# A change to a kernel

A Trainium2 kernel in raw Bass. Each change is traced through the code before it is run; then its result is given, and at the end why.

## The inputs

From the reference program:

~~~python
D_MODEL = 1024
BATCH = 1
SEQ = 512
DEPTH = 1
CHUNK = 64
POOL_WIDTH = D_MODEL // 2
POOL_GROUPS = 4
POOL_GROUP_DIM = POOL_WIDTH // POOL_GROUPS
POOL_WINDOWS = (2, 4, 8, 16)
CONV_WIDTH = D_MODEL // 2
CONV_K = 31
D_FF = 4 * D_MODEL
IN_COLS = POOL_WIDTH + 2 * CONV_WIDTH + 2 * D_MODEL
EPS = 1e-6
NSA_HEADS = 8
NSA_KV_GROUPS = 2
NSA_HPG = NSA_HEADS // NSA_KV_GROUPS
NSA_HEAD_DIM = 64
N_NSA_BRANCH = 3
CMP_LEN = 32
CMP_STRIDE = 16
CMP_HIDDEN = 128
SLC_LEN = 64
SLC_TOPK = 16
WINDOW = 512
Q_BLOCK = 128
FORCE_SCORE = 1.0e4
GLA_HEADS = 4
GLA_DK = 64
GLA_DV = 128
GLA_GATE_RANK = 16
GLA_GATE_TAU = 16.0
GLA_CHUNK = 64
ROPE_THETA = 500000.0
ROPE_DIM = NSA_HEAD_DIM // 4
D_FF_2 = (8 * D_MODEL + 3 * 256 - 1) // (3 * 256) * 256
NEG_INF = -1e30
NSA_Q_COLS = NSA_HEADS * NSA_HEAD_DIM
NSA_KV_COLS = N_NSA_BRANCH * 2 * NSA_KV_GROUPS * NSA_HEAD_DIM
NSA_GATE_COLS = NSA_HEADS * N_NSA_BRANCH
GLA_QK_COLS = GLA_HEADS * GLA_DK
GLA_V_COLS = GLA_HEADS * GLA_DV
def setup_inputs(seed=0):
    out = dict(first_inputs(seed))
    for name, value in second_inputs(seed + 1).items():
        if name != "x":
            out[name + "_2"] = value
    return out
def setup_inputs(seed=0):
    import zlib
    import numpy as np
    out = dict(_drawn_inputs(seed))
    spreads = {}
    factors = {'conv_b': 2.851,
     'conv_ln_b': 5.95,
     'norm_mix_2': 6.48,
     'cmp_pe_k_2': 8.0,
     'cmp_pe_v_2': 38.038,
     'cmp_k_w1_2': 3.97,
     'cmp_k_w2_2': 4.038,
     'gla_gate_b_2': 5.708,
     'gla_norm_2': 8.0,
     'norm_ffn_2': 17.057}
    for name, (base, spread) in spreads.items():
        noise = np.random.default_rng([zlib.crc32(name.encode()), seed]).standard_normal(out[name].shape)
        drawn = base * np.exp(spread * noise) if base else spread * noise
        out[name] = jnp.asarray(drawn.astype(out[name].dtype))
    for name, factor in factors.items():
        out[name] = (out[name] * factor).astype(out[name].dtype)
    return out
~~~

## The kernel

This version passes the check below. Parts that the changes do not touch are left out, as marked.

~~~python
import itertools
import numpy as np
import concourse.bass as bass
from concourse import mybir
from contextlib import ExitStack
P = 128
T = 512
D = 1024
KT = D // P
TT = T // P
POOL_G = 4
CONV_K = 31
# ... lines 13 to 17 left out
N_CMP = 31
GLA_H, GLA_DK, GLA_DV = 4, 64, 128
# ... lines 20 to 24 left out
ROWS = [("norm_mix_pre", 8), ("pool_scale", 4), ("conv_b", 4), ("conv_ln_g", 4), ("conv_ln_b", 4),
# ... lines 26 to 28 left out
ROW0 = {}
_at = 0
for _name, _n in ROWS:
    ROW0[_name] = _at
    _at += _n
N_ROWS = _at
class Count:
    def __init__(self, sem):
        self.sem, self.n, self.extra = sem, 0, 0
    def inc(self, ins):
        self.n += 1
        ins.then_inc(self.sem, 1)
    def wait(self, eng, back=0):
        eng.wait_ge(self.sem, self.n - back + self.extra)
# ... lines 43 to 78 left out
def build(nc, a, out):
    f32, f32r, bf16 = mybir.dt.float32, mybir.dt.float32r, mybir.dt.bfloat16
    ALU, ACT, AX = mybir.AluOpType, mybir.ActivationFunctionType, mybir.AxisListType
    ADD, SUB, MUL, MAX = ALU.add, ALU.subtract, ALU.mult, ALU.max
    def at(name, shape, dt, kb):
        return nc.alloc_sbuf_tensor_at(name, [P] + shape, dt, offset=16512 + int(kb * KB))
    def f(ap):
        return ap.bitcast(f32)
    XT = at("x_T", [KT, T], f32, 0)
    HHI, HLO = at("h_hi", [KT, T], f32r, 16), at("h_lo", [KT, T], f32r, 32)
# ... lines 89 to 92 left out
    CB = 96
    IDENT = at("ident", [P], f32, CB)
    INV = {n: at(f"inv{n}", [P], f32, CB + 0.5 * (1 + j)) for j, n in enumerate((1024, 512, 128))}
    PV, CW = at("param_cols", [P], f32, CB + 2), at("conv_cols", [P], f32, CB + 2.5)
# ... lines 97 to 110 left out
    R1 = 119.5
# ... lines 112 to 140 left out
    G = [nc.alloc_psum_tensor(f"gemm{i}", [P, T], f32) for i in range(4)]
    M = [nc.alloc_psum_tensor(f"misc{i}", [P, T], f32) for i in range(4)]
    ctx = ExitStack()
    sems = {}
    def S(name):
        if name not in sems:
            sems[name] = ctx.enter_context(nc.semaphore(name))
        return sems[name]
    raw_ready = [S(f"raw_ready{i}") for i in range(RING)]
    evac = [S(f"evacuated{i}") for i in range(4)]
    PH, s_at, b_at = {}, 0, 0
# ... lines 152 to 156 left out
        PH[name] = (s_at, n, b_at, bps)
        s_at, b_at = s_at + n, b_at + n * bps
    N_SLABS = s_at
    BLOCKS_BEFORE = []
    for s0, n, b0, bps in PH.values():
# ... lines 162 to 171 left out
    def evac_at(m, i=0, per=0):
        return evac[m % 4], m // 4 + 2 + i * (per // 4)
    EARLY = {PH["up0"][0] + 1: 0, PH["up0"][0] + 2: 1, PH["small"][0]: 2}
    EARLY_RAW, EARLY_HI, EARLY_LO = UPRAW + [SMRAW], UPHI + [SMHI], UPLO + [SMLO]
    RING_SLABS = [s for s in range(N_SLABS) if s not in EARLY]
    SLOT = {s: r % RING for r, s in enumerate(RING_SLABS)}
    PREV = {s: RING_SLABS[r - RING] for r, s in enumerate(RING_SLABS) if r >= RING}
    def raw_of(s):
        return EARLY_RAW[EARLY[s]] if s in EARLY else RAW[SLOT[s]]
    def hi_of(s):
        return EARLY_HI[EARLY[s]] if s in EARLY else WHI[SLOT[s]]
    def lo_of(s):
        return EARLY_LO[EARLY[s]] if s in EARLY else WLO[SLOT[s]]
    def part(t, s):
        if s == PH["small"][0]:
            return t[:, :, 0:P]
        return t[:, 0:6, :] if s >= PH["fdown2"][0] else t[:]
    def col(name, j=0, h=False):
        return PV[:, ROW0[name] + j:ROW0[name] + j + 1]
# ... lines 191 to 199 left out
    W1 = [at(f"cmp_w1_{i}", [16, P], f32, R1 + 8 * i) for i in range(2)]
    A = at("gla_attn", [GLA_H, T], f32, R1 + 16)
    OSB = at("gla_out", [GLA_H, T], f32, R1 + 16)
    RG = at("gla_gate", [GLA_H, T], f32, R1 + 24)
    QG, KG = at("q_gla", [2, T], f32, R1 + 32), at("k_gla", [2, T], f32, R1 + 36)
    VG = at("v_gla", [TT, GLA_H, GLA_DV], f32, R1 + 40)
    CUM, SMALL = at("log_decay", [2, T], f32, R1 + 48), at("lr_and_gates", [T], f32, R1 + 52)
    LEVM = at("level_masks", [LEVELS + 1, P], mybir.dt.uint8, R1 + 54)
    LEV32 = at("level_masks32", [LEVELS + 1, P], f32, R1 + 55)
# ... lines 209 to 215 stand in the diff
    KTOK = at("k_tokens", [TT, GLA_H * GLA_DK], f32, SB + 4)
    VS = [at(f"v_stage{i}", [T], f32, SB + 10 + 2 * i) for i in range(2)]
    QR, QT = at("q_raw", [4, T], f32, R1 + 66), at("q_rope", [4, T], f32, R1 + 32)
    KR, VT = at("k_rope", [2, T], f32, R1 + 74), at("v_tokens", [2, TT, P], f32, R1 + 78)
# ... lines 220 to 232 stand in the diff
    MXC, SMC, FC = (at(n, [TT * HEADS], f32, R1 + 86 + 0.125 * j) for j, n in enumerate(("cmp_max", "cmp_sum", "cmp_factor")))
    NG = [at(f"neg_max{i}", [2], f32, R1 + 86.625 + 0.0625 * i) for i in range(2)]
    SUM = [at(f"row_sum{i}", [2], f32, R1 + 86.75 + 0.0625 * i) for i in range(2)]
    FS = [at(f"o_factor{i}", [2], f32, R1 + 86.5 + 0.0625 * i) for i in range(2)]
    OAHI, OALO = at("oa_hi", [4, T], f32r, R1 + 66), at("oa_lo", [4, T], f32r, R1 + 56)
    FG = [at(f"ffn_now{i}", [T], f32, R1 + 82 + 2 * i) for i in range(2)]
    OTK = at("out_tokens", [TT, D], f32, R1)
    XG = at("x_gained", [KT, T], f32, R1 + 16)
    ROOT_TOK, RSTD_TOK = at("out_root", [TT], f32, SB + 12), at("out_rstd", [TT], f32, SB + 12.5)
    OUT_BANKS = M[0:3] + [G[(PH["fdown2"][2] + k) % 4] for k in (7, 4, 5, 6)] + M[0:1]
    X_BANKS = G + M[1:4] + [G[2]]
    X_ORDER = (2, 0, 1, 3, 4, 5, 6, 7)
    read = [S(f"misc_read{i}") for i in range(4)]
    STEPS = 8 * TT
    SCORE = [M[0:2], G[2:4]]
# ... lines 248 to 255 left out
    def _(sp):
        for t in range(TT):
            sp.dma_start(XTOK[:, t, :], a["x"][0, t * P:(t + 1) * P, :]).then_inc(S(f"x_loaded{t}"), 16)
        def load(s, pieces):
            assert len(pieces) == PIECES[s]
            if s in EARLY:
                if s == PH["small"][0]:
                    sp.wait_ge(S("fhi_ready"), 4 * KT)
                else:
                    sp.wait_ge(S("block_full"), PH["wo"][2])
# ... lines 266 to 268 left out
            if s in PREV:
                sp.wait_ge(S("lo_done"), PREV[s] + 1)
# ... lines 271 to 306 left out
        s0 = PH["small"][0]
# ... lines 308 to 318 left out
        s0 = PH["merge_b"][0]
# ... lines 320 to 323 left out
        s0 = PH["branch2"][0]
# ... lines 325 to 350 left out
    def _(pe):
        def gemm(s, m, kts, col0, hi, lo, ready=None):
            pe.wait_ge(evac[m % 4], m // 4 + 1)
            bank, first = G[m % 4], True
            for n, kt in enumerate(kts):
                if ready:
                    ready(n)
                for w, x in ((hi_of, hi), (hi_of, lo), (lo_of, hi)):
                    last = n == len(kts) - 1 and w is lo_of
                    mm = nc.tensor.matmul(bank[:], w(s)[:, kt, col0:col0 + P], x(n), start=first, stop=last)
                    first = False
# ... lines 362 to 442 left out
        def half_depth(name, j, hi, lo, first=0, count=4):
# ... lines 444 to 514 left out
        misc = [Count(x) for x in read]
        def take(b):
            if misc[b].n or misc[b].extra:
                misc[b].wait(pe)
            misc[b].n += 1
            return M[b]
        hlo = H2
        s0, _, m0, _ = PH["small"]
# ... lines 523 to 525 left out
        def first_in():
# ... lines 527 to 540 left out
            for n, (s, c0, m) in enumerate(blocks):
# ... lines 542 to 546 left out
                mm.then_inc(S("block_full"), 1)
        first_in()
        pe.wait_ge(*evac_at(m0))
# ... lines 550 to 553 left out
        for j in range(2):
            nc.tensor.matmul(take(2 + j)[:], W2G[0:16, j * P:(j + 1) * P], SMALL[0:16, :], start=True, stop=True).then_inc(S("decay_in"), 1)
        slab(s0 + 2, h(UHI), h(ULO))
        slab(s0 + 3, h(HHI), h(HLO), ready=h_ready(hlo))
        def to_tokens(src, bank, sem):
# ... lines 559 to 561 left out
        def v_head(hd):
            pe.wait_ge(*evac_at(BLOCKS_BEFORE[s0 + 3] + hd))
# ... lines 564 to 571 left out
        def level(l):
# ... lines 573 to 576 left out
            for j in range(2):
                banks = take(2 * j), take(2 * j + 1)
                for c in range(TT):
                    cs = slice(c * P, (c + 1) * P)
                    for q in range(2):
                        rows = slice(GLA_DK * q, GLA_DK * q + GLA_DK)
# ... lines 583 to 585 left out
        def half(j, b):
            s = s0 + j
            m = BLOCKS_BEFORE[s] + b
            if b == 0:
                pe.wait_ge(S("lo_done"), s + 1)
            gemm(s, m, range(KT), P * b, h(HHI), h(HLO))
        def v_branch(i):
            pe.wait_ge(*evac_at(BLOCKS_BEFORE[s0 + 7] + 3 + 2 * i))
            to_tokens(VS[i], take(0), "vb_T")
        def gate_block(x):
            half(12 + x // 2, x % 2)
# ... lines 597 to 609 left out
        misc[0].wait(pe)
        misc[1].wait(pe)
        for j in range(2):
            bank = take(2 + j)
            for c in range(3):
                for q in range(2):
                    hd = 2 * j + q
                    mm = nc.tensor.matmul(bank[q * 64:q * 64 + 64, c * P:(c + 1) * P], KTOK[:, c, hd * 64:hd * 64 + 64],
# ... lines 618 to 620 left out
        misc[2].wait(pe)
        misc[3].wait(pe)
        pe.wait_ge(S("ql_ready"), 2 * LEVELS + 2)
        for j in range(2):
            banks = take(2 * j), take(2 * j + 1)
            for c in range(TT):
                cs = slice(c * P, (c + 1) * P)
# ... lines 628 to 635 left out
        gate_block(0)
        gate_block(1)
        for hd in range(GLA_H):
            pe.wait_ge(S("gla_sq_ready"), hd + 1)
            bank = take(0) if hd == 0 else bank
            nc.tensor.matmul(bank[32 * hd:32 * hd + 32, :], INV[128][:, 0:32], SQH[hd], start=True, stop=True).then_inc(S("gla_mean"), 1)
        gate_block(2)
        pe.wait_ge(S("gla_rstd"), 1)
        for hd in range(GLA_H):
            nc.tensor.matmul(take((hd + 1) % 4)[:], ONE32[32 * hd:32 * hd + 32, :], RS4[32 * hd:32 * hd + 32, :],
                             start=True, stop=True).then_inc(S("gla_rstd_full"), 1)
        gate_block(3)
        pe.wait_ge(*evac_at(BLOCKS_BEFORE[s0 + 11] + 1))
        for n in range(6):
            x = KR[:, n, :] if n < 2 else QR[:, n - 2, :]
# ... lines 651 to 678 stand in the diff
        for g in range(2):
            nc.tensor.matmul(banks[g][:].rearrange("p (t h n) -> p t h n", h=4, n=32), IDENTB[:],
                             CMPMB[:].unsqueeze(2).broadcast_to([P, TT, 4, 32]), start=True, stop=False)
        for t in range(TT):
            for q in range(4):
                o = P * t + 32 * q
                for g in range(2):
                    mm = nc.tensor.matmul(banks[g][:, o:o + N_CMP], QR[64 * g:64 * g + 64, q, t * P:(t + 1) * P],
# ... lines 687 to 692 stand in the diff
            bank = take(t // 2) if t % 2 == 0 else bank
            for g in range(2):
                mm = nc.tensor.transpose(bank[:, (2 * (t % 2) + g) * P:(2 * (t % 2) + g + 1) * P],
                                         PC[:].rearrange("p t h n -> p t (h n)")[:, t, P * g:P * (g + 1)], IDENT[:])
            mm.then_inc(S("probs_T_full"), 1)
        sM, _, mM, _ = PH["merge_a"]
        def gate_matmuls(first, last):
            for x in range(first, last):
                bl, kt, n = x // 24, x % 24 // 3, x % 3
                m, s = mM + bl, sM + bl // 2
                if x % 48 == 0:
                    pe.wait_ge(S("lo_done"), s + 1)
                if x % 24 == 0:
                    if bl < 2:
                        for b in range(mM - 4, mM):
                            if b % 4 == bl:
                                pe.wait_ge(*evac_at(b))
                    else:
                        pe.wait_ge(*evac_at(m - 2))
                w, y = ((hi_of, HHI), (hi_of, HLO), (lo_of, HHI))[n]
                mm = nc.tensor.matmul(G[bl % 2][:], w(s)[:, kt, P * (bl % 2):P * (bl % 2) + P], y[:, kt, :],
                                      start=x % 24 == 0, stop=x % 24 == 23)
                if x % 24 == 23:
                    mm.then_inc(S("block_full"), 1)
        def scores(step):
# ... lines 718 to 723 left out
            if t:
                for g in range(2):
                    rows = slice(64 * g, 64 * g + 64)
                    nc.tensor.matmul(banks[g][:, 0:w], QT[rows, q, w:w + P], KR[rows, i, 0:w], start=False, stop=False)
            for g in range(2):
                rows = slice(64 * g, 64 * g + 64)
                nc.tensor.matmul(banks[g][:, w:w + P], QT[rows, q, w:w + P], KR[rows, i, w:w + P],
                                 start=False, stop=True).then_inc(S("scores_full"), 1)
        def transpose_probs(step, g):
            t, q = step // 8, step % 4
            pe.wait_ge(S("probs_scaled"), 2 * step + g + 1)
            bank = take(2)
# ... lines 736 to 747 left out
        def values(step):
            t, i, q = step // 8, step % 8 // 4, step % 4
            misc[2].wait(pe)
# ... lines 751 to 756 left out
        misc[0].wait(pe)
        misc[1].wait(pe)
        scores(0)
        for b in range(mM - 4, mM):
            if b % 4 >= 2:
                pe.wait_ge(*evac_at(b))
        scores(1)
        gate_matmuls(0, GATE_DONE[0])
        for step in range(STEPS):
# ... lines 766 to 775 left out
        s0, _, b0, _ = PH["branch2"]
        for bl in (6, 7):
            pe.wait_ge(*evac_at(mM + bl))
        for j in range(4):
            pe.wait_ge(S("lo_done"), s0 + j + 1)
# ... lines 781 to 785 left out
        s0, _, b0, _ = PH["fup0"]
        pe.wait_ge(S("lo_done"), s0 + 1)
# ... lines 788 to 822 left out
    def _(act):
# ... lines 824 to 932 left out
        s0, _, b0, _ = PH["wo"]
# ... lines 934 to 993 left out
        for k in range(KT):
            act.wait_ge(S("x_ready"), KT + k + 1)
            nc.scalar.activation(UHI[:, k, :], XT[:, k, :], ACT.Copy, scale=col("norm_mix_2", k)).then_inc(S("u_hi_ready"), 1)
# ... lines 997 to 999 left out
        nc.scalar.activation(RSTD[:], M[2][:], ACT.Copy).then_inc(S("mlp_rstd"), 1)
        h_hi(KT)
        s0, _, m0, _ = PH["small"]
        A_, same = nc.scalar.activation, Count(S("scalar_step"))
        def split(j):
            split_hi(s0 + j)
        def copy_out(m, dst, func=ACT.Copy, **kw):
            full(m)
            A_(dst, G[m % 4][:], func, **kw).then_inc(evac[m % 4], 1)
        split(3)
        act.wait_ge(S("gates_T"), 1)
        A_(GTH[:], M[1][:, 0:TT * 64].rearrange("p (t n) -> p t n", n=64)[:, :, 32:56], ACT.Tanh, scale=0.5).then_inc(read[1], 1)
        for j in range(2):
            act.wait_ge(read[2 + j], 1)
            same.inc(A_(SQ[j][:], QL[:, j, :], ACT.Abs))
        act.wait_ge(S("ones_ready"), 1)
        for j in range(2):
            same.wait(act, 1)
            same.inc(A_(SQ[j][:], SQ[j][:], ACT.Exp, scale=-1.0))
        for j in range(2):
            same.wait(act, 1 - j)
            A_(HS[j][:], SQ[j][:], ACT.Ln, bias=ONEB[:]).then_inc(S("softplus_ready"), 1)
        split(4)
        act.wait_ge(*evac_at(m0 + 3))
        act.wait_ge(*evac_at(m0 + 4))
        for hd in range(2):
            copy_out(m0 + 5 + hd, VS[hd][:])
        split(5)
        def v_out(hd):
            act.wait_ge(S("v_T"), hd + 1)
            A_(VG[:, :, hd, :], M[hd][:].rearrange("p (c d) -> p c d", d=P), ACT.Copy).then_inc(read[hd], 1)
        for hd in range(2):
            v_out(hd)
        for hd in range(2):
            copy_out(m0 + 7 + hd, VS[hd][:])
        split(6)
        def r_out(hd):
            full(m0 + 9 + hd)
            A_(RG[:, hd, :], G[(m0 + 9 + hd) % 4][:], ACT.Tanh, scale=0.5).then_inc(S("r_tanh"), 1)
        def level(l):
            for j in range(2):
                act.wait_ge(S("dd_ready"), 2 * l + j + 1)
                same.inc(A_(HS[j][:], HS[j][:], ACT.Abs))
                same.wait(act)
# ... lines 1044 to 1046 left out
                A_(SQ[j][:], HS[j][:], ACT.Exp, scale=-1.0 / 16).then_inc(S("decay_ready"), 1)
        mk = BLOCKS_BEFORE[s0 + 7]
# ... lines 1049 to 1059 left out
        for k in range(7):
# ... lines 1061 to 1063 left out
            for i in range(2):
                if k == 4 + 2 * i:
                    act.wait_ge(S("vb_T"), i + 1)
                    A_(VT[:, i, :, :], M[0][:].rearrange("p (c d) -> p c d", d=P), ACT.Copy).then_inc(read[0], 1)
            if k < LEVELS - 2:
                level(k + 2)
            elif k == LEVELS - 2:
                for j in range(2):
                    act.wait_ge(S("dd_ready"), 2 * LEVELS + j + 1)
                    same.inc(A_(HS[j][:], HS[j][:], ACT.Abs))
                    same.wait(act)
                    act.wait_ge(S("ql_ready"), 2 * LEVELS - 1 + j)
                    act.wait_ge(S("kl_ready"), 2 * LEVELS - 1 + j)
                    A_(SQ[j][:], HS[j][:], ACT.Exp, scale=-1.0 / 16).then_inc(S("decay_ready"), 1)
        for j in range(2):
            act.wait_ge(S("kl_ready"), 2 * LEVELS + 1 + j)
            A_(SQ[j][:], CUM[:, j, :], ACT.Exp, scale=1.0 / 16).then_inc(S("q_decay"), 1)
            A_(EL[:, j, :], CUM[:, j, P - 1:T:P], ACT.Exp, scale=1.0 / 16).then_inc(S("chunk_decay"), 1)
        def q_out(k):
            copy_out(mk + k, dests[k], scale=HD ** -0.5)
        def gate_out(x):
            m = BLOCKS_BEFORE[s0 + 12] + x
            copy_out(m, GT[:, KT + (x + 4) % KT, :], ACT.Tanh, scale=0.5)
        q_out(7)
        split(12)
        for j in range(2):
            act.wait_ge(S("k_T"), j + 1)
            A_(KTOK[:, :, j * P:(j + 1) * P], M[j][:].rearrange("p (c d) -> p c d", d=P), ACT.Copy).then_inc(read[j], 1)
# ... lines 1092 to 1095 left out
        for hd in range(GLA_H):
            A_(OSB[:, hd, :], M[hd][:], ACT.Copy).then_inc(read[hd], 1)
        for hd in range(GLA_H):
            act.wait_ge(read[hd], (13, 12, 12, 12)[hd])
            A_(SQH[hd], OSB[:, hd, :], ACT.Square).then_inc(S("gla_sq_ready"), 1)
        act.wait_ge(S("gla_mean"), GLA_H)
        A_(RS4[:], M[0][:], ACT.Sqrt, bias=EPSB[:]).then_inc(read[0], 1)
        split(14)
        A_(TMP16[:, 0:1], EPSB[:], ACT.Tanh)
        for hd in range(GLA_H):
            act.wait_ge(S("ob_ready"), hd + 1)
# ... lines 1107 to 1120 stand in the diff
        for g in range(2):
            act.wait_ge(read[2 + g], 16)
            x = PC[:, :, 4 * g:4 * g + 4, :]
            A_(x, x, ACT.Exp).then_inc(S("cmp_probs"), 1)
        for p in range(2):
            act.wait_ge(S("probs_T_full"), 2 * (p + 1))
            A_(PCT[p][:], M[p][:].rearrange("p (c d) -> p c d", d=P), ACT.Copy).then_inc(read[p], 1)
        gate_out(6)
        gate_out(7)
        sM, _, mM, _ = PH["merge_a"]
        def a_out(bl):
            full(mM + bl)
            A_(GT[:, bl, :], G[bl % 2][:], ACT.Tanh, scale=0.5).then_inc(evac[(mM + bl) % 4], 1)
        def probs(step):
            t, q = step // 8, step % 4
            w = (t + 1) * P
            for g in range(2):
# ... lines 1138 to 1140 left out
                A_(PB[q % 2][:, g, 0:w], SCORE[step % 2][g][:, 0:w], ACT.Exp, bias=NG[q % 2][:, g:g + 1],
                   accum_out=SUM[q % 2][:, g:g + 1]).then_inc(S("exp_done"), 1)
        def scale_probs(step):
            t, q = step // 8, step % 4
            act.wait_ge(S("factor_ready"), step + 1)
            for g in range(2):
                x = PB[q % 2][:, g, 0:(t + 1) * P]
                A_(x, x, ACT.Copy, scale=FS[q % 2][:, g:g + 1]).then_inc(S("probs_scaled"), 1)
        def oa_hi(t):
            act.wait_ge(S("pv_done"), 8 * t + 8)
            A_(OAHI[:, :, t * P:(t + 1) * P], M[3][:].rearrange("p (q n) -> p q n", n=P), ACT.Copy).then_inc(S("oa_hi_ready"), 1)
# ... lines 1152 to 1154 left out
        for step in range(STEPS):
# ... lines 1156 to 1172 left out
        s0 = PH["branch2"][0]
        for k in range(KT):
# ... lines 1175 to 1177 left out
            A_(HHI[:, k, :], HS[k % 2][:], ACT.Copy, scale=0.5).then_inc(S("hhi_ready"), 1)
        def x_square(base):
            def evacuate(j, m, i):
                act.wait_ge(*evac_at(m, i, 4))
                act.wait_ge(S("sq_added"), base + max(j, 1) + 4 * i)
                A_(SQ[j % 2][:], XT[:, j + 4 * i, :], ACT.Square).then_inc(S("ysq_ready"), 1)
            return evacuate
        s0, _, b0, _ = PH["wout"]
        last = x_square(2 * KT)
        for k in range(KT):
# ... lines 1188 to 1192 left out
            act.wait_ge(*evac_at(b0 + k))
            A_(NHI[:, k, :], XT[:, k, :], ACT.Copy, scale=col("norm_ffn_2", k)).then_inc(S("ffn_in_hi"), 1)
# ... lines 1195 to 1197 left out
        A_(RSTD[:], M[1][:], ACT.Copy).then_inc(S("mlp_rstd"), 1)
        def gate_up(name, ch):
            s0, n, b0, _ = PH[name]
            for i in range(n // 2):
                for j in range(2):
                    if s0 + j + 2 * i > PH["fup0"][0]:
                        split_hi(s0 + j + 1 + 2 * i)
                    for b in range(2):
                        m = b0 + 2 * j + b
                        act.wait_ge(*evac_at(m, i, 4))
                        if j == 0:
                            A_(SQ[b][:], HS[b][:], ACT.Tanh, scale=0.5).then_inc(S("ffn_tanh"), 1)
                        else:
                            A_(EHI[ch % 2][:, b + 2 * i, :], FG[b][:], ACT.Copy, scale=0.5).then_inc(S("fhi_ready"), 1)
# ... lines 1212 to 1216 left out
        s0, _, b0, _ = PH["fdown2"]
        last = x_square(3 * KT)
        for k in range(KT):
# ... lines 1220 to 1224 left out
            if k < KT - 1:
                A_(XG[:, k, :], XT[:, k, :], ACT.Copy, scale=col("norm_final_2", k)).then_inc(S("x_gained"), 1)
        act.wait_ge(S("mean_ready"), 7)
        A_(ROOT_TOK[:], M[3][:, 0:TT], ACT.Sqrt, bias=EPSB[:]).then_inc(S("out_rooted"), 1)
# ... lines 1229 to 1235 left out
    def _(dve):
        V = nc.vector
# ... lines 1238 to 1244 left out
        step = Count(S("vector_step"))
# ... lines 1246 to 1248 left out
                V.tensor_tensor(part(lo_of(s), s), part(raw_of(s), s), f(part(hi_of(s), s)), SUB).then_inc(S("lo_done"), 1)
# ... lines 1250 to 1318 left out
        def weave(n, *channels):
            while n and any(taps_done[c] < CONV_K for c in channels):
                for c in channels:
# ... lines 1322 to 1328 left out
                    else:
                        dve.wait_ge(S("vector_step"), tap_at[c])
                        ins = V.scalar_tensor_tensor(y, x, w, y, MUL, ADD)
# ... lines 1332 to 1496 left out
        for k in range(KT):
            dve.wait_ge(S("u_hi_ready"), k + 1)
            V.scalar_tensor_tensor(ULO[:, k, :], XT[:, k, :], col("norm_mix_2", k), f(UHI[:, k, :]), MUL, SUB).then_inc(S("u_lo_ready"), 1)
        invert_rows(4)
        s0, _, m0, _ = PH["small"]
        split_lo(s0 + 2)
        dve.wait_ge(S("mlp_rstd"), 2)
        def scaled_out(m, dst, by=1.0):
            full(m)
            V.scalar_tensor_tensor(dst, G[m % 4][:], by, RSTD[:], MUL, MUL).then_inc(evac[m % 4], 1)
# ... lines 1507 to 1511 left out
        for k in range(KT):
            dve.wait_ge(S("hhi_ready"), 3 * KT + k + 1)
            V.tensor_tensor(HLO[:, k, :], HN[:, k, :], f(HHI[:, k, :]), SUB).then_inc(S("hlo_ready"), 1)
# ... lines 1515 to 1517 left out
        def chunks(ap, n=P):
            return ap.rearrange("p (c n) -> p c n", n=n)
        dve.wait_ge(read[1], 1)
        V.tensor_scalar(GATES[:], GTH[:], 0.5, 0.5, MUL, ADD).then_inc(S("gates_ready"), 1)
        dve.wait_ge(S("masks_small"), 1)
        for j in range(2):
            dve.wait_ge(S("decay_in"), j + 1)
            V.tensor_scalar(QL[:, j, :], M[2 + j][:], col("gla_gate_b_2", j), None, ADD).then_inc(read[2 + j], 1)
# ... lines 1526 to 1528 left out
        for j in range(2):
            dve.wait_ge(S("softplus_ready"), j + 1)
            step.inc(V.scalar_tensor_tensor(QL[:, j, :], QL[:, j, :], 0.0, HS[j][:], ALU.min, SUB))
            step.wait(dve)
            V.tensor_tensor_scan(CUM[:, j, :], RESET[:], QL[:, j, :], 0.0, MUL, ADD).then_inc(S("cum_ready"), 1)
        for j in range(4, 7):
            split(j)
        def r_gate(hd):
            m = m0 + 9 + hd
            dve.wait_ge(S("r_tanh"), hd + 1)
            V.scalar_tensor_tensor(RG[:, hd, :], RG[:, hd, :], 1.0, G[m % 4][:], ADD, MUL).then_inc(evac[m % 4], 1)
        def distance(l):
            n = P >> l if l < LEVELS else P
            at_ = n // 2 - 1 if l < LEVELS else P - 1
            for j in range(2):
# ... lines 1544 to 1547 left out
                V.tensor_tensor(chunks(HS[j][:], n), c, c[:, :, at_:at_ + 1].broadcast_to([P, T // n, n]), SUB).then_inc(S("dd_ready"), 1)
# ... lines 1549 to 1554 left out
        def pick(l):
            for hd in range(GLA_H):
                dve.wait_ge(S("level_full"), 4 * l + hd + 1)
                V.copy_predicated(chunks(A[:, hd, :]), LEVM[:, l:l + 1, :].broadcast_to([P, TT, P]), chunks(M[hd][:])).then_inc(read[hd], 1)
# ... lines 1559 to 1582 left out
        for j in range(2):
            dve.wait_ge(S("update_full"), j + 1)
            u = M[2 + j]
            step.inc(V.tensor_copy(ST[:, j, 0, :], u[:, 0:P]))
            step.wait(dve)
            step.inc(V.scalar_tensor_tensor(ST[:, j, 1, :], ST[:, j, 0, :], EL[:, j, 1:2], u[:, P:2 * P], MUL, ADD))
            step.wait(dve)
            V.scalar_tensor_tensor(ST[:, j, 2, :], ST[:, j, 1, :], EL[:, j, 2:3], u[:, 2 * P:3 * P], MUL, ADD).then_inc(read[2 + j], 1)
        split(13)
        step.inc(V.memset(ONE32[:], 1.0 / 32))
        dve.wait_ge(read[0], 14)
        step.wait(dve)
        V.reciprocal(RS4[:], RS4[:]).then_inc(S("gla_rstd"), 1)
        split(14)
        for hd in range(GLA_H):
            b = (hd + 1) % 4
            dve.wait_ge(S("gla_rstd_full"), hd + 1)
            V.scalar_tensor_tensor(OSB[:, hd, :], OSB[:, hd, :], col("gla_norm_2"), M[b][:], MUL, MUL).then_inc(read[b], 1)
            dve.wait_ge(read[b], (15, 13, 13, 13)[b])
# ... lines 1602 to 1611 stand in the diff
                dve.wait_ge(S("ropes_ready"), n - 1)
            V.tensor_tensor(SQ[n % 2][:], M[n % 4][:], SIN[:], MUL).then_inc(read[n % 4], 1)
# ... lines 1614 to 1635 stand in the diff
        dve.wait_ge(S("blocks_zero"), 1)
        for g in range(2):
# ... lines 1638 to 1643 stand in the diff
            dve.wait_ge(S("cmp_scores"), g + 1)
            step.inc(V.reduce_max(mx, x, AX.X))
            step.wait(dve)
            step.inc(V.tensor_scalar(mx, mx, -1e29, None, MAX))
            step.wait(dve)
            V.tensor_tensor(PC[:, :, 4 * g:4 * g + 4, :], x, mx.unsqueeze(3).broadcast_to([P, TT, 4, 32]), SUB).then_inc(read[2 + g], 1)
        for g in range(2):
            sm = SMC[:, 16 * g:16 * g + 16].rearrange("p (t h) -> p t h", h=4)
            dve.wait_ge(S("cmp_probs"), g + 1)
            step.inc(V.reduce_sum(sm, PC[:, :, 4 * g:4 * g + 4, :], AX.X))
            step.wait(dve)
            step.inc(V.tensor_scalar(sm, sm, 1e-30, None, MAX))
            step.wait(dve)
            step.inc(V.reciprocal(sm, sm))
            step.wait(dve)
            step.inc(V.tensor_tensor(FC[:].rearrange("p (t h) -> p t h", h=HEADS)[:, :, 4 * g:4 * g + 4], sm,
                                     GATES[:, :, 12 * g:12 * g + 12:3], MUL))
        for g in range(2):
            x = PC[:, :, 4 * g:4 * g + 4, :]
            step.wait(dve, 1 - g)
            V.tensor_tensor(x, x, FC[:].rearrange("p (t h) -> p t h", h=HEADS)[:, :, 4 * g:4 * g + 4].unsqueeze(3).broadcast_to([P, TT, 4, 32]),
# ... lines 1665 to 1671 left out
        def probs_copy(s, g):
            w = (s // 8 + 1) * P
            dve.wait_ge(S("probs_T_full"), 4 + 2 * s + g + 1)
            V.tensor_copy(PT[g][:, 0:w], M[2][:, 0:w]).then_inc(read[2], 1)
        def factor(s):
            t, i, q = s // 8, s % 8 // 4, s % 4
            dve.wait_ge(S("exp_done"), 2 * s + 2)
            step.inc(V.reciprocal(FS[q % 2][:], SUM[q % 2][:]))
            step.wait(dve)
            V.tensor_tensor(FS[q % 2][:], FS[q % 2][:], GATES[:, t, 3 * q + 1 + i:24:12], MUL).then_inc(S("factor_ready"), 1)
        def oa_lo(t):
            dve.wait_ge(S("oa_hi_ready"), t + 1)
            cols = slice(t * P, (t + 1) * P)
            V.tensor_tensor(OALO[:, :, cols], M[3][:].rearrange("p (q n) -> p q n", n=P), f(OAHI[:, :, cols]), SUB).then_inc(S("oa_lo_ready"), 1)
# ... lines 1686 to 1698 left out
        dve.wait_ge(S("lo_done"), PH["branch2"][0] + 1)
        merge("branch2", 4 * KT, 0.5)
        def add_to_x(j, m, i):
            full(m, i, 4)
            x = XT[:, j + 4 * i, :]
            V.tensor_tensor(x, x, G[m % 4][:], ADD).then_inc(evac[m % 4], 1)
        def ffn_in_lo(k):
            dve.wait_ge(S("ffn_in_hi"), k + 1)
            V.scalar_tensor_tensor(NLO[:, k, :], XT[:, k, :], col("norm_ffn_2", k), f(NHI[:, k, :]), MUL, SUB).then_inc(S("ffn_in_lo"), 1)
        s0, _, b0, _ = PH["wout"]
# ... lines 1709 to 1721 left out
        def gate_up(name, ch):
            s0, n, b0, _ = PH[name]
            for i in range(n // 2):
                for j in range(2):
                    if s0 + j + 2 * i > PH["fup0"][0]:
                        split_lo(s0 + j + 1 + 2 * i)
                    for b in range(2):
                        m = b0 + 2 * j + b
                        full(m, i, 4)
                        if j == 0:
                            V.tensor_tensor(HS[b][:], G[m % 4][:], RSTD[:], MUL).then_inc(evac[m % 4], 1)
                            dve.wait_ge(S("ffn_tanh"), KT * ch + b + 1 + 2 * i)
                            fstep.inc(V.scalar_tensor_tensor(HS[b][:], SQ[b][:], 1.0, HS[b][:], ADD, MUL))
                            fstep.wait(dve)
                            fstep.inc(V.tensor_tensor(HS[b][:], HS[b][:], RSTD[:], MUL))
                        else:
                            k = KT * ch + b
                            fstep.wait(dve)
                            dve.wait_ge(S("hlo_ready"), fbase + k - 1 + 2 * i)
                            V.tensor_tensor(FG[b][:], HS[b][:], G[m % 4][:], MUL).then_inc(evac[m % 4], 1)
                            dve.wait_ge(S("fhi_ready"), F2 + k + 1 + 2 * i)
                            V.scalar_tensor_tensor(ELO[ch % 2][:, b + 2 * i, :], FG[b][:], 0.5,
                                                   f(EHI[ch % 2][:, b + 2 * i, :]), MUL, SUB).then_inc(S("hlo_ready"), 1)
# ... lines 1745 to 1749 left out
        s0, _, b0, _ = PH["fdown2"]
# ... lines 1751 to 1755 left out
        dve.wait_ge(*evac_at(b0 + KT - 1))
# ... lines 1757 to 1761 left out
        for k in DVE_TILES:
            dve.wait_ge(S("out_T"), k + 1)
            V.tensor_tensor(OTK[:, :, k * P:(k + 1) * P], OUT_BANKS[k][:].rearrange("p (t d) -> p t d", d=P),
                            RSTD_TOK[:].unsqueeze(2).broadcast_to([P, TT, P]), MUL).then_inc(S("out_ready"), 1)
    @block.gpsimd
    def _(pool):
        Q = nc.gpsimd
        Q.memset(VP[:, :, 0:30], 0.0).then_inc(S("pads_ready"), 1)
        gstep = Count(S("gpsimd_step"))
        def window_sum(g):
            pool.wait_ge(*evac_at(2 * CC + g))
            src = UP[g % 2]
            for l in range(g + 1):
                sh, lo = 1 << l, (2 << l) - 1
                dst = S2[l % 2]
                if l:
                    gstep.wait(pool)
                elif g:
                    pool.wait_ge(S("pooled_ready"), g)
                ins = Q.tensor_tensor(dst[:, lo:16 + T], src[:, lo:16 + T], src[:, lo - sh:16 + T - sh], ADD)
# ... lines 1782 to 1787 left out
        for k in range(KT):
            ins = Q.tensor_tensor(lo_of(0)[:, k, :], raw_of(0)[:, k, :], f(hi_of(0)[:, k, :]), SUB)
        ins.then_inc(S("lo_done"), 1)
        pool.wait_ge(S("hlo_ready"), KT)
        for i in range(2):
            Q.memset(UP[i][:, 0:16], 0.0).then_inc(S("pads_ready"), 1)
        for g in range(POOL_G):
            window_sum(g)
        def merge_sum(name, base, lo_base):
            s0, n, b0, bps = PH[name]
            for i in range(n // 2):
                for k in range(4):
                    m = b0 + 2 * k + 1
                    pool.wait_ge(*evac_at(m, i, 8))
                    pool.wait_ge(*evac_at(m - 1, i, 8))
                    pool.wait_ge(S("hlo_ready"), lo_base + k - 1 + 4 * i)
                    Q.tensor_tensor(HS[k % 2][:], GT[:, k + 4 * i, :], GT[:, KT + k + 4 * i, :], ADD).then_inc(S("merged_ready"), 1)
        for k in range(KT):
            pool.wait_ge(*evac_at(PH["pool_out"][2] + k))
            pool.wait_ge(*evac_at(PH["conv_out"][2] + k))
            if k >= 2:
                pool.wait_ge(S("hlo_ready"), KT + k - 1)
            Q.tensor_tensor(HS[k % 2][:], GT[:, k, :], GT[:, KT + k, :], ADD).then_inc(S("merged_ready"), 1)
        def add_squares(n, mean_at, ready):
            pool.wait_ge(S("mean_ready"), mean_at)
            Q.memset(SQA[:], 0.0).then_inc(S("sq_added"), 1)
            for j in range(KT - 1):
                pool.wait_ge(*ready(j))
                pool.wait_ge(S("sq_added"), KT * n + 1 + j)
                Q.tensor_tensor(SQA[:], SQA[:], SQ[j % 2][:], ADD).then_inc(S("sq_added"), 1)
        b0 = PH["wo"][2]
        add_squares(0, 1, lambda j: evac_at(b0 + j))
        add_squares(1, 3, lambda j: (S("ysq_ready"), j + 1))
        pool.wait_ge(S("block_full"), PH["small"][2])
# ... lines 1822 to 1825 left out
        Q.tensor_copy(LEVM[:], LEV32[:]).then_inc(S("masks_small"), 1)
        Q.memset(ONEB[:], 1.0).then_inc(S("ones_ready"), 1)
        pool.wait_ge(S("block_full"), BLOCKS_BEFORE[PH["small"][0] + 3])
        Q.memset(A[:], 0.0).then_inc(S("attn_zero"), 1)
        pool.wait_ge(S("mean_ready"), 5)
        pool.dma_start(COS[:], a["c_cos"]).then_inc(S("rope_loaded"), 16)
        def decayed_k(l, at_):
            for j in range(2):
                pool.wait_ge(S("decay_ready"), at_ + j + 1)
                if l >= 2:
                    pool.wait_ge(S("level_full"), 4 * (l - 1))
                Q.tensor_tensor(KLS[l % 2][:, j, :], KG[:, j, :], SQ[j][:], MUL).then_inc(S("kl_ready"), 1)
        for l in range(LEVELS + 1):
            decayed_k(l, 2 * l)
        pool.wait_ge(S("level_full"), 4 * LEVELS)
        for i, n in enumerate(("cmp_k_w1_2", "cmp_v_w1_2")):
            pool.dma_start(W1[i][:], a[n][0].rearrange("(j p) h -> p j h", p=P)).then_inc(S("cmp_loaded"), 16)
# ... lines 1843 to 1848 stand in the diff
            pool.wait_ge(S("rotated"), n + 1)
# ... lines 1850 to 1861 stand in the diff
            pool.wait_ge(S("hi_done"), s + 1)
            pool.wait_ge(S("lo_done"), s)
            for k in range(0, KT, 2):
                ins = Q.tensor_tensor(lo_of(s)[:, k:k + 2, :], raw_of(s)[:, k:k + 2, :], f(hi_of(s)[:, k:k + 2, :]), SUB)
            ins.then_inc(S("lo_done"), 1)
        for j in range(1, 5):
            merge_split_lo(sM + j)
        merge_sum("branch2", KT, H2 + KT)
        add_squares(2, 5, lambda j: (S("ysq_ready"), KT + j + 1))
# ... lines 1871 to 1874 left out
def kernel(**inputs):
# ... lines 1876 to 1880 left out
    rows = np.concatenate([np.asarray(inputs[name]).reshape(-1, P) for name, _ in ROWS])
    conv_rows = np.asarray(inputs["conv_w"])[0].reshape(CONV_K * CC, P)
    setup = np.zeros((P, 3, P), np.float32)
    setup[:, 0], setup[:len(rows), 1], setup[:len(conv_rows), 2] = np.eye(P), rows, conv_rows
# ... lines 1885 to 1893 left out
~~~

## The check

Each version is built for the chip and then run in the instruction-level simulator with its race detector on. The run must end, and the outputs must be finite and agree with the reference within bounds. A version can fail by a data race, a semaphore race, a deadlock, NaN or inf, wrong values, a read of memory that it has not written, or a refusal by the build. The simulator fills memory that was never written with NaN and refuses most reads of bytes that still belong to an earlier tile.

## Change 1, to the kernel above

~~~diff
--- before.py
+++ after.py
@@ -209,7 +209,7 @@
     QL, KL = at("q_level", [2, T], f32, R1 + 55), at("k_level", [2, T], f32, R1 + 59)
     QLS, KLS = [at("q_level_even", [2, T], f32, R1), QL], [at("k_level_even", [2, T], f32, R1 + 4), KL]
     RESET = at("chunk_start", [T], f32, R1 + 59)
-    RS4 = at("gla_roots", [T], f32, R1 + 55)
+    RS4 = at("gla_roots", [T], f32, R1 + 56)
     SQH = [SQ[0][:], SQ[1][:], KL[:, 0, :], KL[:, 1, :]]
     ONE32 = at("one_32nd", [P], f32, CB + 6.5)
     ST = at("gla_state", [2, 3, GLA_DV], f32, R1 + 63)
@@ -220,13 +220,13 @@
     RAWC = at("kv_cmp_raw", [2, T], f32, R1 + 82)
     COS, SIN = at("cos", [T], f32, SB + 8), at("sin", [T], f32, R1 + 86)
     OBHI, OBLO = at("ob_hi", [4, T], f32r, R1 + 40), at("ob_lo", [4, T], f32r, R1 + 48)
-    Z = at("cmp_windows", [4, T + 32], f32, R1 + 56)
+    WINDOWS_DONE = (0 + 1 + 2 + 3) + 3 + 16
+    ZP = at("cmp_windows", [2, 16, 2 * 32], f32, R1 + 48)
+    PES = at("cmp_positions_swapped", [2, 16], f32, R1 + 58)
     VBD = at("v_cmp_blocks", [2, 4 * HD], f32, R1 + 82)
     W2 = [at(f"cmp_w2_{i}", [HD], f32, CB + 6 + 0.25 * i) for i in range(2)]
-    HX = [at(f"cmp_hidden{i}", [2 * 32], f32, R1 + 64.5 + 0.25 * i) for i in range(2)]
-    HT = [at(f"cmp_tanh{i}", [2 * 32], f32, R1 + 65 + 0.25 * i) for i in range(2)]
-    HB = at("cmp_bias", [2], f32, R1 + 65.5)
-    KC = at("k_cmp", [32], f32, R1 + 65.625)
+    HT, HX = at("cmp_tanh", [P], f32, R1 + 64.5), at("cmp_hidden", [P], f32, R1 + 65)
+    HXT, KC = at("cmp_hidden_T", [4, 32], f32, R1 + 65.5), at("k_cmp", [32], f32, R1 + 60)
     PC, PCT = at("p_cmp", [TT, HEADS, 32], f32, SB), [at(f"p_cmp_T{p}", [TT, P], f32, (R1 + 84, SB + 12)[p]) for p in range(2)]
     PB = [at(f"probs{i}", [2, T], f32, SB + 4 * i) for i in range(2)]
     PT = [at(f"probs_T{i}", [T], f32, SB + 8 + 2 * i) for i in range(2)]
@@ -651,28 +651,38 @@
             if n == 4:
                 gate_block(4)
             nc.tensor.matmul(take(n % 4)[:], ROT[:], x, start=True, stop=True).then_inc(S("rotated"), 1)
+        pe.wait_ge(S("cmp_loaded"), 16 * 4)
+        pe.wait_ge(S("gpsimd_step"), WINDOWS_DONE)
+        bank = take(2)
+        for j in range(16):
+            for kv in range(2):
+                mm = nc.tensor.matmul(bank[64 * kv:64 * kv + 64, 0:P], ZP[:, kv, j, :], W1[kv][:, j, :], start=j == 0, stop=j == 15)
+        mm.then_inc(S("hidden_full"), 1)
         gate_block(5)
-        pe.wait_ge(S("cmp_loaded"), 16 * 4)
-        pe.wait_ge(S("windows_a"), 4)
-        pe.wait_ge(S("windows_b"), 4)
-        pe.wait_ge(S("positions"), 2)
-        for kv in range(2):
-            bank = take(2 + kv)
-            for j in range(16):
-                mm = nc.tensor.matmul(bank[:, 0:66].rearrange("p (g n) -> p g n", n=33), W1[kv][:, j, :],
-                                      Z[:, 2 * kv:2 * kv + 2, 2 * j:2 * j + T + 1:16], start=j == 0, stop=j == 15)
-            mm.then_inc(S("hidden_full"), 1)
-        gate_block(6)
-        pe.wait_ge(S("hidden_ready"), 1)
+        def gate_part(x, first, last):
+            s = s0 + 12 + x // 2
+            m, b = BLOCKS_BEFORE[s] + x % 2, x % 2
+            if first == 0:
+                pe.wait_ge(S("lo_done"), s + 1)
+                pe.wait_ge(evac[m % 4], m // 4 + 1)
+            for n in range(first, last):
+                w, y = ((hi_of, HHI), (hi_of, HLO), (lo_of, HHI))[n % 3]
+                mm = nc.tensor.matmul(G[m % 4][:], w(s)[:, n // 3, P * b:P * b + P], y[:, n // 3, :], start=n == 0, stop=n == 23)
+            if last == 24:
+                mm.then_inc(S("block_full"), 1)
+        misc[2].wait(pe)
+        nc.tensor.transpose(take(3)[:, 0:P], HX[:], IDENT[:]).then_inc(S("hidden_T"), 1)
+        gate_part(6, 0, 8)
+        misc[3].wait(pe)
         bank = take(0)
         for g in range(2):
-            mm = nc.tensor.matmul(bank[64 * g:64 * g + 64, 0:N_CMP], W2[0][:], HX[0][:, 32 * g:32 * g + N_CMP], start=True, stop=True)
+            mm = nc.tensor.matmul(bank[64 * g:64 * g + 64, 0:N_CMP], W2[0][:], HXT[:, g, 0:N_CMP], start=True, stop=True)
         mm.then_inc(S("kc_full"), 1)
-        pe.wait_ge(S("hidden_ready"), 2)
         bank = take(1)
         for g in range(2):
-            mm = nc.tensor.matmul(bank[0:32, 64 * g:64 * g + 64], HX[1][:, 32 * g:32 * g + 32], W2[1][:], start=True, stop=True)
+            mm = nc.tensor.matmul(bank[0:32, 64 * g:64 * g + 64], HXT[:, 2 + g, :], W2[1][:], start=True, stop=True)
         mm.then_inc(S("vc_full"), 1)
+        gate_part(6, 8, 12)
         misc[0].wait(pe)
         pe.wait_ge(S("masks_ready"), 1)
         banks = take(2), take(3)
@@ -687,6 +697,7 @@
                                           KC[64 * g:64 * g + 64, 0:N_CMP], start=False, stop=t == TT - 1 and q == 3)
                     if t == TT - 1 and q == 3:
                         mm.then_inc(S("cmp_scores"), 1)
+        gate_part(6, 12, 24)
         gate_block(7)
         pe.wait_ge(S("cmp_scaled"), 2)
         for t in range(TT):
@@ -1107,14 +1118,12 @@
             A_(OBHI[:, hd, :], OSB[:, hd, :], ACT.Copy, scale=0.5).then_inc(S("ob_hi_ready"), 1)
         for x in range(4):
             gate_out(x)
-        for n in range(4):
-            kv, g = n // 2, n % 2
-            A_(Z[64:128, n, 0:T - 1], RAWC[64 * g:64 * g + 64, kv, 1:T], ACT.Copy).then_inc(S("windows_b"), 1)
         split(15)
+        act.wait_ge(S("hidden_full"), 1)
+        A_(HT[:], M[2][:, 0:P], ACT.Tanh, scale=0.5).then_inc(S("hidden_tanh"), 1)
+        act.wait_ge(S("hidden_T"), 1)
+        A_(HXT[:].rearrange("p k n -> p (k n)"), M[3][:, 0:P], ACT.Copy).then_inc(read[3], 1)
         act.wait_ge(S("ob_lo_ready"), 4)
-        for kv in range(2):
-            act.wait_ge(read[2 + kv], 15)
-            A_(HT[kv][:], HX[kv][:], ACT.Tanh, scale=0.5).then_inc(S("hidden_tanh"), 1)
         gate_out(4)
         gate_out(5)
         split(16)
@@ -1602,10 +1611,6 @@
             V.tensor_tensor(OSB[:, hd, :], OSB[:, hd, :], RG[:, hd, :], MUL).then_inc(S("ob_ready"), 1)
         dve.wait_ge(S("rope_loaded"), 32)
         for n in range(6):
-            if n == 4:
-                for hd in range(GLA_H):
-                    dve.wait_ge(S("ob_hi_ready"), hd + 1)
-                    V.scalar_tensor_tensor(OBLO[:, hd, :], OSB[:, hd, :], 0.5, f(OBHI[:, hd, :]), MUL, SUB).then_inc(S("ob_lo_ready"), 1)
             dst = KR[:, n, :] if n < 2 else QT[:, n - 2, :]
             dve.wait_ge(S("rotated"), n + 1)
             if n >= 2:
@@ -1614,22 +1619,9 @@
             dve.wait_ge(S("cos_ready"), n + 1)
             dve.wait_ge(read[n % 4], (16, 14, 14, 14, 17, 15)[n])
             V.tensor_tensor(dst, SQ[n % 2][:], HS[n % 2][:], ADD).then_inc(S("ropes_ready"), 1)
-        for n in range(4):
-            kv, g = n // 2, n % 2
-            V.tensor_copy(Z[0:64, n, 0:T], RAWC[64 * g:64 * g + 64, kv, :]).then_inc(S("windows_a"), 1)
-        for kv in range(2):
-            step.inc(V.memset(HX[kv][:], 0.0))
         split(15)
-        for kv in range(2):
-            u = M[2 + kv]
-            dve.wait_ge(S("hidden_full"), kv + 1)
-            step.inc(V.tensor_copy(HB[:, kv:kv + 1], u[:, 32:33]))
-            step.wait(dve)
-            V.tensor_scalar(chunks(HX[kv][:], 32)[:, :, 0:N_CMP], chunks(u[:, 0:66], 33)[:, :, 0:N_CMP],
-                            HB[:, kv:kv + 1], None, ADD).then_inc(read[2 + kv], 1)
-        for kv in range(2):
-            dve.wait_ge(S("hidden_tanh"), kv + 1)
-            V.scalar_tensor_tensor(HX[kv][:], HT[kv][:], 1.0, HX[kv][:], ADD, MUL).then_inc(S("hidden_ready"), 1)
+        dve.wait_ge(S("hidden_tanh"), 1)
+        V.scalar_tensor_tensor(HX[:], HT[:], 1.0, M[2][:, 0:P], ADD, MUL).then_inc(read[2], 1)
         dve.wait_ge(S("kc_full"), 1)
         V.tensor_scalar(KC[:, 0:N_CMP], M[0][:, 0:N_CMP], 0.5, None, MUL).then_inc(read[0], 1)
         dve.wait_ge(S("vc_full"), 1)
@@ -1638,6 +1630,9 @@
             for q in range(4):
                 ins = V.tensor_scalar(VBD[32 * q:32 * q + 32, g, HD * q:HD * q + HD], M[1][0:32, HD * g:HD * g + HD], 0.5, None, MUL)
         ins.then_inc(read[1], 1)
+        for hd in range(GLA_H):
+            dve.wait_ge(S("ob_hi_ready"), hd + 1)
+            V.scalar_tensor_tensor(OBLO[:, hd, :], OSB[:, hd, :], 0.5, f(OBHI[:, hd, :]), MUL, SUB).then_inc(S("ob_lo_ready"), 1)
         for g in range(2):
             x = M[2 + g][:].rearrange("p (t h n) -> p t h n", h=4, n=32)
             mx = MXC[:, 16 * g:16 * g + 16].rearrange("p (t h) -> p t h", h=4)
@@ -1843,6 +1838,27 @@
         pool.wait_ge(S("gla_out_full"), GLA_H)
         for i, n in enumerate(("cmp_k_w2_2", "cmp_v_w2_2")):
             pool.dma_start(W2[i][:], a[n][0]).then_inc(S("cmp_loaded"), 16)
+        pe0 = ROW0["cmp_pe_k_2"]
+        PE_COLS = PV[:, pe0:pe0 + 32].rearrange("p (k j) -> p k j", j=16)
+        for i in range(2):
+            gstep.inc(Q.tensor_copy(PES[64 * i:64 * i + 64], PE_COLS[64 - 64 * i:128 - 64 * i]))
+            gstep.wait(pool)
+        gstep.inc(Q.memset(ZP[:].rearrange("p k j (g n) -> p (k j g) n", n=32)[:, :, N_CMP:32], 0.0))
+        mk = BLOCKS_BEFORE[PH["small"][0] + 7]
+        for kv in range(2):
+            pool.wait_ge(*evac_at(mk + kv))
+            for g in range(2):
+                rows = slice(64 * g, 64 * g + 64)
+                sub = RAWC[rows, kv, :].rearrange("p (n j h) -> p h j n", j=8, h=2)
+                for h in range(2):
+                    pe_cols = (PE_COLS if g == h else PES)[rows, kv, :]
+                    for jj in range(2):
+                        gstep.wait(pool)
+                        gstep.inc(Q.tensor_tensor(ZP[64 * h:64 * h + 64, kv, 8 * jj:8 * jj + 8, 32 * g:32 * g + N_CMP],
+                                              sub[:, h, :, jj:jj + N_CMP],
+                                              pe_cols[:, 8 * jj:8 * jj + 8].unsqueeze(2).broadcast_to([64, 8, N_CMP]), ADD))
+        assert gstep.n == WINDOWS_DONE
+        gstep.wait(pool)
         pool.wait_ge(S("rope_loaded"), 32)
         for n in range(6):
             x = KR[:, n, :] if n < 2 else QR[:, n - 2, :]
@@ -1850,12 +1866,6 @@
             if n >= 2:
                 pool.wait_ge(S("ropes_ready"), n - 1)
             Q.tensor_tensor(HS[n % 2][:], x, COS[:], MUL).then_inc(S("cos_ready"), 1)
-        pool.wait_ge(S("ob_lo_ready"), GLA_H)
-        for kv, name in enumerate(("cmp_pe_k_2", "cmp_pe_v_2")):
-            Q.tensor_copy(Z[:, 2 * kv:2 * kv + 2, T:T + 32:2],
-                          PV[:, ROW0[name]:ROW0[name] + 16].unsqueeze(1).broadcast_to([P, 2, 16])).then_inc(S("positions"), 1)
-        pool.wait_ge(S("windows_a"), 4)
-        pool.wait_ge(S("windows_b"), 4)
         Q.memset(VBD[:], 0.0).then_inc(S("blocks_zero"), 1)
         sM = PH["merge_a"][0]
         def merge_split_lo(s):
~~~

### Trace

1. The hunks, in order.
   - `RS4` moves from R1+55 to R1+56 (2 KiB).
   - `Z` gives way to `ZP` (R1+48, 2·16·64·4 = 8 KiB, ending at R1+56) and `PES` (R1+58, 128 bytes). `HT`, `HX`, `HXT` go to R1+64.5, 65 and 65.5 (512 bytes each), `KC` to R1+60. `WINDOWS_DONE` is 6+3+16 = 25.
   - PE: the hidden matmuls go to bank M[2] with 64-row outputs, `HX` is transposed into M[3], and gate block 6 is split into `gate_part` ranges 0-8, 8-12, 12-24.
   - ACT: the `windows_b` copies go; one tanh and one copy into `HXT` with `read[3]` arrive.
   - DVE: `OBLO` moves behind the `VBD` copies; the windows, `HB` and the memsets go; one `HX` instruction with `read[2]` remains.
   - Pool: it builds `PES` and `ZP` under `gpsimd_step`; the positions and their waits go.

2. Pool count. `window_sum(g)` runs g+1 levels and waits on the previous one when `l` is nonzero. If the last level does not count in `gpsimd_step`, the steps are 0+1+2+3 = 6; the signalling lines are left out. Two `PES` copies give 8, the memset 9, and kv, g, h, jj give 16 more: 25. `assert gstep.n == WINDOWS_DONE` would stop the build on any other count. The PE wait `S("gpsimd_step"), WINDOWS_DONE` therefore names the last add, and every add is preceded by `gstep.wait(pool)`, so 25 implies all of them.

3. Is the cross-partition pool copy safe? `PES[0:64]` takes `PE_COLS[64:128]`, and i=1 the reverse. The Trainium skill's GPSIMD page warns that consecutive Pool instructions do not order the cores. Here `gstep.wait(pool)` follows each copy, so readers see finished bytes. Each add has both inputs starting at partition 64g and its output at 64h; all three are SBUF f32 with two free dimensions. No PSUM operand is present.

4. Window arithmetic. `sub` views time as 16n+2j+h. First trip kv=0, g=0, h=0, jj=0: times 16n+2j go to `ZP[0:64, 0, 0:8, 0:31]`. Middle trip g=0, h=1, jj=1: times 16(n+1)+2j+1 go to `ZP[64:128, kv, 8:16, 0:31]`. Last trip g=1, h=1, jj=1 ends at n+jj = 31, time 511, inside 512. `W1` has row 128j+p, so p = 64h+d means position 2j+h: it matches. Position columns hold (h,d) on partition 64h+d; when g differs from h the swapped `PES` supplies the same value on rows 64g. Column 31 of every 32 is zeroed by the memset. `PE_COLS` needs the v rows to follow the k rows directly in `ROWS`, and those lines are left out.

5. Does `ZP` overwrite live bytes? R1+48 to R1+56 holds `CUM`, `SMALL`, `LEVM` and the first KiB of `QL`. The pool writes only after `gla_out_full` reaches 4. The output matmuls wait `ql_ready` at `2 * LEVELS + 2`, and `misc[2]`, `misc[3]`, which stand behind the state update that reads `EL`, made from `CUM`. `LEVM` is read by `pick`, which builds `A` ahead of the output. `RS4` now lies at 56 to 58, between `ZP` and `PES`; at its old place it would have shared 55 to 56 with `ZP`. The move closes that.

6. The removed pool wait on `ob_lo_ready` used to cover `RS4` and `SQH` under `Z`. Neither touches `ZP` or `PES`. `KC` at 60 lies in `SQH[2]`, but DVE writes it after `kc_full`, and PE issued the `gla_mean` matmuls earlier; the TensorE page says matmuls complete in program order. `HT`, `HX` and `HXT` lie in `ST`, read before `gla_out_full`. `OALO` ends at R1+64 and comes with attention, after `KC` is consumed.

7. `RAWC` and `VBD`. Pool waits `evac_at(mk + kv)`, the ACT copies into `RAWC`, then reads. `VBD` zeroing follows the closing `gstep.wait(pool)`, so no read of `RAWC` is pending. `PCT[0]` is written far behind `hidden_full`.

8. `OBLO` covers the same bytes as `ZP`. DVE writes it after `vc_full`, which PE raises after the hidden matmuls. Its source `OSB` must live until then: `gate_out(4)` remains behind `act.wait_ge(S("ob_lo_ready"), 4)`, as before.

9. Hidden matmul. lhsT is [128,64], rhs [128,128], output rows 64kv to 64kv+63. Two groups are open in M[2] together, each with its own start. The PSUM page makes the zero region bank × written quadrants, so quadrants 0-1 and 2-3 are independent. The last instruction, j=15 kv=1, raises `hidden_full`, and PE order covers kv=0.

10. Bank counts. After the ropes `read` is 17, 15, 14, 14. `take(2)` waits 14; DVE raises `read[2]` to 15; `misc[2].wait` asks 15. `take(3)` waits 14; ACT raises 15; `misc[3].wait` asks 15. `KC` makes `read[0]` 18, `VBD` makes `read[1]` 16. The score banks wait 15 and DVE raises 16, which ACT's `read[2 + g], 16` expects.

11. Collision or stale read on M[2]? ACT reads first; DVE waits `hidden_tanh` before its own read. The `HX` instruction takes one PSUM input. (1+tanh(u/2))·u is twice silu, and the existing 0.5 factors on `KC` and `VBD` halve it. The transpose puts kv, g, n in columns, so `HXT[:, g]` is k and `HXT[:, 2 + g]` is v.

12. Deadlock? PE reaches `hidden_full` after the ropes, which need pool's cosines, now behind the windows; those need only evacuations and `gla_out_full`. ACT runs `gate_out` 0-3 and `split(15)` before waiting. DVE splits 15 before `hidden_tanh`, so `gate_part(6, 0, 8)` finds its slab, and its bank was freed by an earlier gate. ACT's `HXT` copy frees PE for `kc_full` and `vc_full`; DVE then does `OBLO`; only then does ACT need `ob_lo_ready`. No cycle appears. `masks_ready` has its producer left out.

13. `gate_part` keeps n from 0 to 23 with start at 0 and stop at 23, term order n%3 and tile n//3, and one `block_full` before block 7. The interleaved matmuls use M banks, so its bits survive.

14. The forecast is a pass. The riskiest access is pool's early write of `ZP` and `PES` over `CUM`, `LEVM` and `QL`; `pool.wait_ge(S("gla_out_full"), GLA_H)` closes it. What remains is unseen: row order in `ROWS`, and any left-out wait on a count such as `hidden_full`.

Verdict before the run: it passes the check (chance of passing: 82 in 100).

### Result

The version passed the check. It also gave the right result on a Trainium2 chip.

## Why change 1 passed

A near version failed with a data race:

~~~text
RaceCondition: Single-core race (core 0)
WRITE(gla_roots_150) without proper synchronization with prior op WRITE(cmp_windows_165) which is Pool instruction #80, but this WRITE is only synchronized with Pool instructions through #73.
Prior Instruction I-12015 :  PL Memset wait:S[gpsimd_step]>=8 out=[dt.float32@cmp_windows_165_set+31:[[2048, 128], [32, 64]]] mode=Const constant=0  update:S[gpsimd_step]++1
Current Instruction I-9059 : ACT Activation wait:S[gla_mean]>=4 out=[dt.float32@gla_roots_150_set:[[512, 128], [1, 512]]] in=[dt.float32@misc0_set:[[512, 128], [1, 512]], dt.float32@eps_65_set:[[1, 128], [1, 1]], 1, 0] func=ActivationFunctionType.Sqrt  update:S[misc_read0]++1
~~~

From that version to this one:

~~~diff
--- before.py
+++ after.py
@@ -210,5 +210,5 @@
     QLS, KLS = [at("q_level_even", [2, T], f32, R1), QL], [at("k_level_even", [2, T], f32, R1 + 4), KL]
     RESET = at("chunk_start", [T], f32, R1 + 59)
-    RS4 = at("gla_roots", [T], f32, R1 + 55)
+    RS4 = at("gla_roots", [T], f32, R1 + 56)
     SQH = [SQ[0][:], SQ[1][:], KL[:, 0, :], KL[:, 1, :]]
     ONE32 = at("one_32nd", [P], f32, CB + 6.5)
~~~

The place where this could most easily have broken is the end of `ZP`. It takes 2·16·64·4 = 8 KiB from `R1 + 48`, so it ends at `R1 + 56`. `RS4` takes 2 KiB. At `R1 + 55` its first KiB is the last KiB of `ZP` (kv = 1, j = 12 to 15). The line `RS4 = at("gla_roots", [T], f32, R1 + 56)` puts it at 56 to 58, directly after `ZP` and directly before `PES` at `R1 + 58`.

No semaphore orders the two writers. Pool starts on `ZP` after `pool.wait_ge(S("gla_out_full"), GLA_H)`; ACT writes `RS4` after `gla_mean` reaches 4. Neither wait concerns the other, so only the addresses keep them apart.

The near version differs in this offset alone. Its message names the pair: the Pool Memset I-12015 on `cmp_windows`, waiting `gpsimd_step` >= 8, and the ACT Sqrt I-9059 on `gla_roots`, synchronized with Pool only through #73 while the memset is #80. The rule comes from the message and the code: two engines' writes to shared bytes need a wait between them. On a chip, roots or windows could be overwritten; not run for the near version.

Before the change `RS4`, at 55 to 57, shared the first KiB of `Z`, which starts at `R1 + 56`. Only the DVE and ACT window copies wrote there, and they stand behind `dve.wait_ge(S("gla_rstd_full"), hd + 1)` and `act.wait_ge(S("ob_ready"), hd + 1)`, so after the matmuls that read `RS4`.

The trace in hindsight. Step 5 decided it: it compared `RS4` at 55 with `ZP` ending at 56 and named the shared KiB, which is the near version's fault. One claim in step 6 is false: the removed pool wait on `ob_lo_ready` did not cover `RS4`, because Pool wrote only columns `T:T + 32:2` of `Z`, the first of them at `R1 + 58`, beyond the old end of `RS4` at 57. The slip does not touch the verdict. The recount agrees: 6 + 2 + 1 + 16 = 25, and the message's wait of 8 on the memset confirms the 6 + 2 that step 2 could only assume, since the signalling lines are left out. Step 5 lists `SMALL` among the old owners without closing its readers; the clean run finds no race there. Step 4 rested on the unseen row order in `ROWS`, and step 12 on the unseen producer of `masks_ready`; the correct values and the completed run settle both. The trace names no second fault.

To carry over. When a new buffer is laid over old ones at fixed SBUF offsets and is written earlier than the buffer it replaces, add up its end address and check each neighbour that another engine writes without a wait on it; overlap of a single KiB is a race.
